# A change to a kernel

A Trainium2 kernel in raw Bass. Each change is traced through the code before it is run; then its result is given, and at the end why.

## The inputs

From the reference program:

~~~python
D_MODEL = 1024
BATCH = 1
SEQ = 256
DEPTH = 2
HEAD_DIM = 64
GRID_W = 64
Q_BLOCK = 128
EPS = 1e-6
NEG_BIG = -1e30
F_MIN = 1e-6
A_HEADS = 6
A_KV_HEADS = 2
ROPE_THETA = 10000.0
B_HEADS = 4
B_KEY_DIM = 64
B_CHUNK = 64
C_HEADS = 6
C_KV_HEADS = 2
C_BRANCHES = ((128, 1), (512, 4), (2048, 16))
D_FF = 2816
CONV_W = 3
A_W = A_HEADS * HEAD_DIM
B_W = B_HEADS * HEAD_DIM
B_K = B_HEADS * B_KEY_DIM
C_W = C_HEADS * HEAD_DIM
MIX_W = A_W + B_W + C_W
SPLITS = (A_W, A_KV_HEADS * HEAD_DIM, A_KV_HEADS * HEAD_DIM,
          B_K, B_K, B_K, B_W, B_W,
          C_W, C_KV_HEADS * HEAD_DIM, C_KV_HEADS * HEAD_DIM)
IN_W = sum(SPLITS)
CONV_CH = 512
CONV_K = 3
FOX_HEADS = 8
FOX_WIDTH = FOX_HEADS * HEAD_DIM
EVEN_IN = 3 * CONV_CH + 3 * FOX_WIDTH + FOX_HEADS
NSA_GROUPS = 4
NSA_HPG = 4
NSA_HEADS = NSA_GROUPS * NSA_HPG
NSA_WIDTH = NSA_HEADS * HEAD_DIM
NSA_KV = NSA_GROUPS * HEAD_DIM
CMP_LEN = 32
CMP_STRIDE = 16
SLC_LEN = 64
SLC_TOPN = 16
WINDOW = 512
SLC_QCHUNK = 16
def setup_inputs(seed=0):
    out = dict(first_inputs(seed))
    for name, value in second_inputs(seed + 1).items():
        if name != "x":
            out[name + "_2"] = value
    return out
def setup_inputs(seed=0):
    import zlib
    import numpy as np
    out = dict(_drawn_inputs(seed))
    spreads = {}
    factors = {'norm_g': 4.089,
     'a_q_norm': 8.0,
     'a_k_norm': 8.0,
     'b_out_norm': 8.0,
     'c_q_norm': 8.0,
     'c_k_norm': 8.0,
     'conv_b': 5.767,
     'ada_b_2': 5.015,
     'norm_g_2': 2.739,
     'even_q_g_2': 56.248,
     'even_k_g_2': 56.525,
     'odd_b_gate_2': 64.0,
     'odd_q_g_2': 47.817,
     'odd_k_g_2': 43.206,
     'odd_cmp_pos_2': 50.295,
     'rel_table_2': 26.28,
     'even_b_f_2': 30.912,
     'odd_cmp_w1_2': 3.312,
     'odd_cmp_w2_2': 2.738,
     'peer_w_q_2': 3.102,
     'peer_keys_2': 3.149,
     'peer_u_2': 3.807,
     'peer_v_2': 3.122}
    for name, (base, spread) in spreads.items():
        noise = np.random.default_rng([zlib.crc32(name.encode()), seed]).standard_normal(out[name].shape)
        drawn = base * np.exp(spread * noise) if base else spread * noise
        out[name] = jnp.asarray(drawn.astype(out[name].dtype))
    for name, factor in factors.items():
        out[name] = (out[name] * factor).astype(out[name].dtype)
    return out
~~~

## The kernel

This version passes the check below. Parts that the changes do not touch are left out, as marked.

~~~python
import math
from contextlib import ExitStack
import numpy as np
import concourse.bass as bass
from concourse import mybir
F32 = mybir.dt.float32
BF16 = mybir.dt.bfloat16
U32 = mybir.dt.uint32
ALU = mybir.AluOpType
ACT = mybir.ActivationFunctionType
AX = mybir.AxisListType
P = 128
D = 1024
T = 256
HD = 64
DC = D // P
TT = T // P
DEPTH = 2
# ... lines 19 to 22 left out
FC = FF // P
GRID_W = 64
SCALE = HD ** -0.5
UNIT = 1024
RING = 8
ADA_RING = 4
ADA = 6 * DC
N_CMP, CMP_LEN, CMP_STRIDE = 15, 32, 16
NSA_H, REL_BUCKETS, REL_MAX = 16, 32, 128
# ... lines 32 to 35 left out
PH, NK, TOPK = 8, 128, 16
U_IN, U_OUT, U_UP, U_DOWN = 22, DC, 2 * FC, FC
# ... lines 38 to 42 left out
B_PEER = (B_FOX + U_FOX + U_PQ, B_FOX + U_FOX + U_PQ + 2 * NK + U_NSA + U_PQ)
B_NSA = B_PEER[0] + 2 * NK
# ... lines 45 to 50 stand in the diff
        for name, k in (("ng1", DC), ("ng2", DC), ("cw0", 2 * FC), ("cw1", 2 * FC), ("cw2", 2 * FC), ("cb", 2 * FC),
                        ("aq", 1), ("ak", 1), ("cq", 1), ("ck_lo", 1), ("ck_hi", 1), ("bo", 1), ("lb", 4)):
# ... lines 53 to 60 left out
        at[name] = n
        n += k
    return at, n
# ... lines 64 to 71 stand in the diff
N_ALIBI, N_LM, N_CAUSAL = 6 * 384, 7 * P, 384
def constants():
# ... lines 74 to 79 left out
    rot = np.zeros((P, P))
# ... lines 81 to 127 left out
    one = np.zeros((REL_BUCKETS + 1, 2 * T), np.float32)
    for k in range(REL_BUCKETS):
        one[k] = (b == k) & (n >= 0)
    one[REL_BUCKETS] = n < 0
# ... lines 132 to 141 left out
def lay_out(x):
    A = np.asarray
# ... lines 144 to 187 left out
        at, cols = r * (REL_BUCKETS + 1), slice(r * NSA_H, (r + 1) * NSA_H)
# ... lines 189 to 205 left out
        rows = g["w_out"][l].reshape(16, HD, D)
# ... lines 207 to 239 left out
    rows = g["odd_w_out_2"][0].reshape(16, HD, D)
# ... lines 241 to 251 left out
    out["small"] = np.ascontiguousarray(np.concatenate([bd[0], bd[1], keys[0].reshape(P, -1), keys[1].reshape(P, -1)], 1))
    u = g["peer_u_2"].reshape(DEPTH, NK, NK, DC, P)
# ... lines 254 to 259 stand in the diff
    with ctx:
        sb = lambda name, shape, dt=F32: ctx.enter_context(nc.sbuf_tensor(name, shape, dt))
        sems = {}
        def sem(name):
            if name not in sems:
                sems[name] = ctx.enter_context(nc.semaphore(name))
            return sems[name]
# ... lines 267 to 273 stand in the diff
        std = sb("std", [P, T])
        rstd = sb("rstd", [P, T])
# ... lines 276 to 281 left out
        extra = sb("extra", [P, 2 * UNIT])
        arena = sb("arena", [P, 128 * T])
        top = [0]
        def place(*shape):
            n = int(np.prod(shape))
            v = arena[:, top[0]:top[0] + n]
            top[0] += n
            assert top[0] <= 128 * T, top[0]
            if len(shape) == 1:
                return v
            names = "abcde"[:len(shape)]
            return v.rearrange(f"p ({' '.join(names)}) -> p {' '.join(names)}", **dict(zip(names[1:], shape[1:])))
        const = lambda name: consts[:, CONST[name][0]:CONST[name][1]]
        ident, ones, blk, rot = const("ident"), const("ones"), const("blk"), const("rot")
        cos, sin, iota, half, lvl = const("cos"), const("sin"), const("iota"), const("half"), const("lvl")
        sel8 = const("sel8").rearrange("p (h m) -> p h m", h=8)
        cmask = const("cmask").rearrange("p (t n) -> p t n", t=TT)
# ... lines 299 to 314 left out
        after_levels, top[0] = top[0], levels
# ... lines 316 to 321 left out
        top[0] = after_levels
# ... lines 323 to 336 left out
        top[0] = mixers
# ... lines 338 to 340 left out
        top[0] = levels
        ada_first = [place(D) for _ in range(6)]
        top[0] = mixers
        ada_first += [place(D) for _ in range(10)]
        assert len(ada_first) == 16
        late_row = hT[:, 0:4].rearrange("p c t -> p (c t)")
        late_junk = hT[:, 4:8].rearrange("p c t -> p (c t)")
        ada_slot = lambda n: ada_first[n] if n < 16 else (ada[:, n % 4] if n % 4 < 2 else extra[:, (n % 2) * D:(n % 2 + 1) * D])
        top[0] = mixers
# ... lines 350 to 355 left out
        top[0] = mixers
# ... lines 357 to 362 left out
        top[0] = 0
        relc = place(2 * T + REL_W)
        bias = place(NSA_H, T)
# ... lines 366 to 372 left out
        kzc = place(2, 2, N_CMP)
        gates = place(TT, 48)
# ... lines 375 to 409 stand in the diff
        gate_banks = [[lev[k][:, :] for k in range(2)], [four[:, 1024 * k:1024 * (k + 1)] for k in range(2)]]
        S = lambda u: lev[0][:, 512 * (u % 2):512 * (u % 2) + 512].rearrange("p (h k) -> p h k", h=2)
# ... lines 412 to 457 left out
        freed = lambda *j: (sem(f"freed{job[j] % 4}"), job[j] // 4 + 1)
# ... lines 459 to 476 left out
        def nsa_units():
            us = []
            for c in range(8):
                g2, j = c // 4, c % 4
                for t in range(TT):
                    for br in range(2):
                        at = (8 * g2 + j) * 3 + 1 + br
# ... lines 484 to 492 left out
        ADA_TURNS = [[24] + [2] * FC + [6] * 4, [0] + [2] * (FC - 4) + [0] * 8]
# ... lines 494 to 499 stand in the diff
            def seq(ins, signal=chain, value=None):
                if value is None:
                    n[signal] = n.get(signal, 0) + 1
                    ins.then_inc(sem(signal), 1)
                    eng.wait_ge(sem(signal), n[signal])
                else:
                    ins.then_inc(signal, 1)
                    eng.wait_ge(signal, value)
            return seq
        @ex.sync
        def _(sp):
# ... lines 511 to 523 left out
            def load_unit(src, u):
                if u >= RING:
                    sp.wait_ge(sem("units_used"), u - RING + 1)
                sp.dma_start(ring[:, u % RING].rearrange("p c n -> p (c n)"), src)\
                    .then_inc(sem(f"unit_in{u % RING}"), 16)
            load_ada(4)
            sp.dma_start(xT[:, :, :], io["xT_in"]).then_inc(sem("x_in"), 16)
            sp.dma_start(consts[:, 0:FIRST], io["consts"][:, 0:FIRST]).then_inc(sem("ones_in"), 16)
            load_ada(12)
            for l in range(DEPTH):
                turns = iter(ADA_TURNS[l][1:])
# ... lines 535 to 541 stand in the diff
                        sp.dma_start(crow[:, 1], io["c_rows"][:, 1]).then_inc(sem("c2_in"), 16)
                    if k == U_IN + 5:
                        load_ada(ADA_TURNS[l][0])
                    at = k - (U_IN + U_OUT)
# ... lines 546 to 551 left out
            def load_experts(p):
                late = io["ada"][3].rearrange("(g k) p n -> g k p n", k=RING)
                def groups_of(side, g0, g1, beside=False):
                    base = B_PEER[p] + side * NK
                    groups = io[("peer_u", "peer_v")[side]][p].rearrange("(g k) p n -> g k p n", k=RING)[g0:g1]
                    with sp.Fori(0, g1 - g0) as g:
                        for k in range(RING):
# ... lines 559 to 562 left out
                            if beside:
                                sp.wait_ge(sem("late_used"), g * RING + (k + 1))
                                sp.dma_start(extra[:, (k % 2) * D:(k % 2 + 1) * D].rearrange("p (o n) -> p o n", o=1),
                                             late[bass.ds(g, 1), k].rearrange("o p n -> p o n"))\
                                    .then_inc(sem(f"late_in{k % 2}"), 16)
                groups_of(0, 0, NG)
                if p:
# ... lines 570 to 576 stand in the diff
            sp.dma_start(w2bd[:, :, :].rearrange("p a m -> p (a m)"), io["small"][:, 0:2 * P]).then_inc(sem("w2_in"), 16)
# ... lines 578 to 583 left out
                    sp.wait_ge(sem("sums_y"), 1)
# ... lines 585 to 592 left out
        def _(pe):
# ... lines 594 to 703 left out
                    pe.wait_ge(sem("consts_in"), 16)
# ... lines 705 to 766 left out
            def scores_of_keys(p):
# ... lines 768 to 773 left out
                for k in range(8):
# ... lines 775 to 777 left out
                    for j in range(2):
                        h = 2 * (k % 4) + j
                        mm(b[:, j * T:(j + 1) * T], qP[:, h, (k // 4) * P:(k // 4 + 1) * P], keysb[:, :],
                           signal=filled("ps", p, k)[0] if j else None)
            def experts(p):
# ... lines 783 to 816 stand in the diff
                        mm_(lev[t][:, o * P:(o + 1) * P], chosen[:, t, o].rearrange("p h r -> p (h r)"), ident,
# ... lines 818 to 847 stand in the diff
                ins = nc.tensor.matmul(o, lhsT, rhs, start=True, stop=True)
                if signal is not None:
                    ins.then_inc(signal, 1)
# ... lines 851 to 974 left out
        def _(act):
            seq = counter(act, "act_chain")
            A = nc.scalar.activation
            def wait(*sv):
                act.wait_ge(*sv)
            def norm(o):
                A(tiny[:, :], epsc[:, :], ACT.Sqrt).then_inc(sem("act_free"), 1)
# ... lines 982 to 1042 left out
            def experts(p):
# ... lines 1044 to 1047 left out
                for k in range(8):
                    wait(*filled("ps", p, k))
                    A(sP[:, k // 4, 2 * (k % 4):2 * (k % 4) + 2], bank_of("ps", p, k)[:, :]
# ... lines 1051 to 1075 stand in the diff
            wait(sem("params_in"), 16)
# ... lines 1077 to 1083 left out
                    A(crow[:, 1], crow[:, 1], ACT.Silu).then_inc(sem("c_silu"), 1)
# ... lines 1085 to 1169 left out
                    A(v[:, :, hh, hh * HD:(hh + 1) * HD], src, ACT.Copy).then_inc(signal if hh and signal else sem("act_free"), 1)
# ... lines 1171 to 1280 left out
        def _(pool):
            G = nc.gpsimd
            seq = counter(pool, "pool_chain")
            def attention(name, us, u0):
                for k in range(len(us)):
# ... lines 1286 to 1289 left out
                    for hh in range(2):
                        ins = G.tensor_scalar(dg[:, u % 4, hh], ident, rinv[:, u % 4, hh:hh + 1], None, ALU.mult)
                        ins.then_inc(sem("diag_ready") if hh else sem("diag_half"), 1)
            pool.wait_ge(sem("consts_in"), 16)
            for l in range(DEPTH):
                for k in range(8):
                    pool.wait_ge(sem("decays"), (l * 8 + k + 1) * 4)
                    pool.wait_ge(sem("keys_ready"), l + 1)
                    G.tensor_tensor(ek[:, k % 2], ek[:, k % 2], fk, ALU.mult).then_inc(sem("keys_decayed"), 1)
                attention(("att", l), units_of(l), l * NATT)
                for k in range(FC):
                    g = l * FC + k
# ... lines 1302 to 1325 stand in the diff
            seq = counter(dve, "dve_chain")
            def wait(*sv):
                dve.wait_ge(*sv)
            ada_n = [0]
            def do_ada(k):
                for _ in range(min(k, EARLY - ada_n[0])):
# ... lines 1332 to 1336 left out
                    if n == DEPTH * ADA:
                        wait(sem("c_silu"), 2)
                    l, ch = n // ADA, n % ADA
                    seq(V.tensor_tensor_reduce(out=junk, in0=ada_slot(n), in1=crow[:, l // DEPTH], scale=1.0,
# ... lines 1341 to 1355 stand in the diff
                for w in range(2):
                    if a <= 3 * w + 1 < b:
                        g = col(f"ng{w + 1}", l, 0, DC) if l < DEPTH else col("png", None, ((l - DEPTH) * 2 + w) * DC, DC)
                        seq(V.tensor_scalar(gscale[:, l, w], mod[:, l, 3 * w + 1], 1.0, None, ALU.add))
                        seq(V.tensor_tensor(gscale[:, l, w], gscale[:, l, w], g, ALU.mult))
# ... lines 1361 to 1436 left out
            wait(sem("c_silu"), 1)
# ... lines 1438 to 1446 left out
                    wait(sem("consts_in"), 16)
# ... lines 1448 to 1488 left out
                        seq(V.tensor_tensor(r2, bank_of("rot", l, i)[:, :].rearrange("p (a t) -> p a t", a=2), bc(sin), ALU.mult),
                            freed("rot", l, i)[0], freed("rot", l, i)[1])
# ... lines 1491 to 1559 left out
            def k_norms(dst, raw, rs, lo, hi):
                for hh, g in enumerate((lo, hi)):
                    last = V.scalar_tensor_tensor(out=dst[:, :, hh], in0=raw, scalar=g, in1=rs, op0=ALU.mult, op1=ALU.mult)
# ... lines 1563 to 1610 stand in the diff
                seq(V.tensor_tensor(chT[:, 3], chT[:, 2], chT[:, 4], ALU.subtract))
                seq(V.tensor_copy(chT[:, 2], part_b))
                seq(V.tensor_copy(part_b, chT[:, 3]))
# ... lines 1614 to 1654 stand in the diff
                                           scalar=mod[:, 2 + p, 5, c:c + 1], in1=xT[:, c], op0=ALU.mult, op1=ALU.add)\
                        .then_inc(sem("x_ready" if c % 2 else "x_half"), 1)
                dve.wait_ge(sem("x_ready"), 4 * (6 + 2 * p))
            norm(4)
# ... lines 1659 to 1664 stand in the diff
            R8 = slice(0, 8)
# ... lines 1666 to 1752 left out
            dve.sem_inc(sem("vN_ready"), 1)
            attention(("attN",), nsa_units(), N0)
            residual(("nsaout",), 3, 2)
# ... lines 1756 to 1762 stand in the diff
    arrays = lay_out(inputs)
    nc = bacc.Bacc("TRN2", target_bir_lowering=False, num_devices=1)
    io = {n: nc.dram_tensor("in_" + n, arrays[n].shape, F32, kind="ExternalInput").ap() for n in INPUTS}
# ... lines 1766 to 1769 left out
~~~

## The check

Each version is built for the chip and then run in the instruction-level simulator with its race detector on. The run must end, and the outputs must be finite and agree with the reference within bounds. A version can fail by a data race, a semaphore race, a deadlock, NaN or inf, wrong values, a read of memory that it has not written, or a refusal by the build. The simulator fills memory that was never written with NaN and refuses most reads of bytes that still belong to an earlier tile.

## Change 1, to the kernel above

~~~diff
--- before.py
+++ after.py
@@ -45,6 +45,13 @@
 FOX_ORDER = (6, 7, 8, 9, 12, 0, 1, 2, 3, 4, 5, 10, 11)
 NSA_ORDER = (0, 1, 2, "w1", 3, 4, 5, 6, 7, 8, 10, 9)
 NG = NK // RING
+NS = 64
+ND = T - NS
+SLOTS = P // NS
+NR = PH * TOPK // SLOTS
+ROWS = 4
+GATES = ND // 4
+GPG = GATES // (NG // 2)
 def columns():
     at, n = {}, 0
     for l in range(DEPTH):
@@ -64,8 +71,8 @@
 COL, N_COL = columns()
 CONST = {}
 _n = 0
-for _name, _k in (("ident", P), ("ones", P), ("blk", P), ("rot", P), ("cos", T), ("sin", T), ("iota", P),
-                  ("half", 2), ("lvl", 8), ("sel8", 8 * P), ("cmask", 2 * N_CMP), ("vmask", 8)):
+for _name, _k in (("ident", P), ("ones", P), ("blk", P), ("iota", P), ("half", 2), ("lvl", 8),
+                  ("cmask", 2 * N_CMP), ("vmask", 8), ("rot", P), ("cos", T), ("sin", T), ("sel8", 8 * P)):
     CONST[_name] = (_n, _n + _k)
     _n += _k
 N_CONST = _n
@@ -254,6 +261,10 @@
     out["peer_u"] = np.ascontiguousarray(u.transpose(0, 2, 4, 3, 1)).reshape(DEPTH, NK, P, UNIT)
     v = g["peer_v_2"].reshape(DEPTH, NK, NK, D)
     out["peer_v"] = np.ascontiguousarray(v.transpose(0, 2, 1, 3))
+    rows = np.empty((DEPTH, NK, NK, 2, D), f32)
+    rows[:, :, :, 0] = g["peer_u_2"].reshape(DEPTH, NK, NK, D).transpose(0, 2, 1, 3)
+    rows[:, :, :, 1] = out["peer_v"]
+    out["peer_rows"] = rows.reshape(DEPTH * NK * NK, 2 * D)
     return out
 def build(nc, io, out):
     ctx = ExitStack()
@@ -267,7 +278,8 @@
         ring = sb("ring", [P, RING, DC, P])
         xT = sb("xT", [P, DC, T])
         hT = sb("hT", [P, DC, T])
-        consts = sb("consts", [P, N_CONST])
+        SPENT = CONST["rot"][0]
+        consts = sb("consts", [P, SPENT + 2 * D])
         params = sb("params", [P, N_COL])
         mod = sb("mod", [P, 2 * DEPTH, 6, DC])
         gscale = sb("gscale", [P, 2 * DEPTH, 2, DC])
@@ -375,35 +387,44 @@
         cmx, csm = place(TT, NSA_H), place(TT, NSA_H)
         vrep = place(2, P)
         assert top[0] <= common
-        acts = arena[:, :].rearrange("p (j t) -> p j t", t=T)
-        acts_g = arena[:, :].rearrange("p (g k t) -> p g k t", k=RING, t=T)
-        top[0] = NK // 2 * T
+        acts = arena[:, 0:NK * ND].rearrange("p (j t) -> p j t", t=ND)
+        acts_g = arena[:, 0:NK * ND].rearrange("p (g k t) -> p g k t", k=RING, t=ND)
+        rows = arena[:, NK * ND:NK * ND + ROWS * 2 * D].rearrange("p (b x) -> p b x", b=ROWS)
+        top[0] = NK // 2 * ND
         qP = place(PH, T)
+        cand = qP.rearrange("p h t -> p (h t)").rearrange("p (h a b) -> p h a b", h=PH, a=TOPK)
         sP = place(TT, PH, 2, NK)
         wk = place(T)
         sv = place(TT, PH, 2, TOPK)
         siu = place(TT, PH, 2, TOPK).bitcast(U32)
         sif = place(TT, PH, 2, TOPK)
-        cand = place(PH, TOPK, TOPK)
         cvv = place(TT, PH, TOPK)
         ciu = place(TT, PH, TOPK).bitcast(U32)
         cau = place(TT, 2, PH, TOPK).bitcast(U32)
         caf = place(TT, 2, PH, TOPK)
         hit = place(PH * TOPK, TOPK)
         chosen = place(TT, 3, PH, TOPK)
-        gsum = place(TT, PH)
-        chT = sb("chT", [P, 5, T])
+        assert top[0] <= NK * ND
+        gsum = sb("gsum", [P, TT, PH])
+        chT = sb("chT", [P, 5, ND])
         keysb = sb("keysb", [P, 2 * NK])
         w2bd = sb("w2bd", [P, 2, P])
-        turn = sb("turn", [P, 2, 4])
         zero = sb("zero", [P, P])
+        fold = sb("fold", [P, NS])
+        xn = consts[:, SPENT:SPENT + D]
+        ysum = consts[:, SPENT + D:SPENT + 2 * D]
+        eid = keysb[:, 0:NR].bitcast(U32)
+        row_gate = keysb[:, NR:2 * NR]
+        row_act = keysb[:, 2 * NR:3 * NR]
+        row_w = keysb[:, 3 * NR:4 * NR]
+        dist = [b[:, 0:2 * P].bitcast(BF16).rearrange("p (t x) -> p t x", t=4) for b in (std, rstd)]
         HALF = NK // 2
         PARTS = 3
         extra_b = extra[:, :].bitcast(BF16)
         hot_r = extra_b[:, 0:8 * P].rearrange("p (b t x) -> p b t x", b=2, t=4)
         hot_c = extra_b[:, 8 * P:8 * P + 8 * PARTS * HALF].rearrange("p (b t s x) -> p b t s x", b=2, t=4, s=PARTS)
-        part_b = extra_b[:, 3072:3072 + T]
-        gate_of = extra[:, 1664:1664 + 4 * HALF].rearrange("p (t j) -> p t j", t=4)
+        part_b = extra_b[:, 3072:3072 + ND]
+        gate_of = extra[:, 1536:1536 + 8 * HALF].rearrange("p (b j t) -> p b j t", b=2, t=4)
         lev = [ctx.enter_context(nc.psum_tensor(f"lev{i}", [P, 1024], F32)) for i in range(2)]
         four = ctx.enter_context(nc.psum_tensor("banks", [P, 2048], F32))
         banks = [four[:, 512 * i:512 * (i + 1)] for i in range(4)]
@@ -494,6 +515,10 @@
         EARLY = 3 * ADA
         FIRST = CONST["ones"][1]
         LATE = NG - ADA // RING
+        EARLY_ROWS = 24
+        dots = lambda n: min(NR, 1 + n // 2) if n else 0
+        sums_by = lambda n: n - dots(n)
+        row_steps = lambda step: EARLY_ROWS + step - step // 3
         ex = ctx.enter_context(nc.Block())
         def counter(eng, chain):
             n = {}
@@ -535,7 +560,7 @@
                 for k in range(U_LAYER):
                     load_unit(io["stream_first"][l * U_LAYER + k], l * U_LAYER + k)
                     if l == 0 and k == 1:
-                        sp.dma_start(consts[:, FIRST:], io["consts"][:, FIRST:]).then_inc(sem("consts_in"), 16)
+                        sp.dma_start(consts[:, FIRST:N_CONST], io["consts"][:, FIRST:]).then_inc(sem("consts_in"), 16)
                     if l == 0 and k == RING - 1:
                         sp.dma_start(mixc, io["mixer_consts"]).then_inc(sem("mixc_in"), 16)
                     if l == 0 and k == RING:
@@ -570,7 +595,7 @@
                     groups_of(1, 0, NG)
                 else:
                     groups_of(1, 0, LATE)
-                    sp.wait_ge(sem("gates_used"), 2 * (T // 4) + 2)
+                    sp.wait_ge(sem("gates_used"), 2 * GATES)
                     sp.dma_start(late_row, io["c_rows"][:, 1]).then_inc(sem("late_row_in"), 16)
                     groups_of(1, LATE, NG, True)
             sp.dma_start(keysb[:, :], io["small"][:, 2 * P:4 * P]).then_inc(sem("keys_in"), 16)
@@ -783,34 +808,42 @@
                 base = B_PEER[p]
                 for k in range(4):
                     pe.wait_ge(*freed("ps", p, 4 + k))
+                for c in range(DC):
+                    mm_(lev[0][:, c * P:(c + 1) * P], hT[:, c, 0:NS].unsqueeze(1).broadcast_to([P, SLOTS, NS]), ident,
+                        sem("xn_filled") if c == DC - 1 else None)
                 def gates_of(half, g, k):
-                    q = (2 * p + half) * (T // 4) + k
-                    g8 = (g - (NG // 2 if half == 0 else 0)) * RING
-                    pe.wait_ge(sem("hot_rows"), g8 + (q + 1))
-                    pe.wait_ge(sem("hot_cols"), g8 + (q + 1))
-                    pe.wait_ge(sem("gates_used"), g8 + (q + 1))
+                    q = (2 * p + half) * GATES + k
+                    pe.wait_ge(sem("hot_rows"), g * GPG + (q + 1))
+                    pe.wait_ge(sem("hot_cols"), g * GPG + (q + 1))
+                    pe.wait_ge(sem("gates_summed"), g * GPG + (q + 1))
                     for t in range(4):
                         ins = nc.tensor.matmul(gate_banks[half][k % 2][:, t * 256:t * 256 + PARTS * HALF],
                                                hot_r[:, k % 2, t], hot_c[:, k % 2, t].rearrange("p s x -> p (s x)"),
                                                start=True, stop=True)
                     ins.then_inc(sem("gates_filled"), 1)
                 def inputs(g0, g1, gates):
-                    with pe.Fori(g0, g1) as g:
+                    with pe.Fori(0, g1 - g0) as g:
                         for k in range(RING):
-                            u = base + k
-                            if gates:
+                            u = base + g0 * RING + k
+                            if gates and k < GPG:
                                 gates_of(0, g, k)
                             pe.wait_ge(sem(f"unit_in{u % RING}"), g * 16 + 16 * (u // RING + 1))
                             if k % 2 == 0:
-                                pe.wait_ge(sem("act_freed"), g * 4 + (p * 4 * NG + k // 2 + 1))
+                                pe.wait_ge(sem("act_freed"), g * 4 + ((p * NG + g0) * 4 + k // 2 + 1))
                             for c in range(DC):
-                                ins = nc.tensor.matmul(banks[k // 2][:, (k % 2) * T:(k % 2 + 1) * T],
-                                                       ring[:, u % RING, c], hT[:, c], start=c == 0, stop=c == DC - 1)
+                                ins = nc.tensor.matmul(banks[k // 2][:, (k % 2) * ND:(k % 2 + 1) * ND],
+                                                       ring[:, u % RING, c], hT[:, c, NS:T], start=c == 0, stop=c == DC - 1)
                                 if c == 0:
                                     ins.then_inc(sem("units_used"), 1)
                                 if c == DC - 1 and k % 2:
                                     ins.then_inc(sem("act_filled"), 1)
-                inputs(0, NG // 2, False)
+                inputs(0, 4, False)
+                pe.wait_ge(sem("chosen"), p * TT + 1)
+                mm_(lev[1][:, 0:3 * P], ident[:, 0:NS].unsqueeze(1).broadcast_to([P, SLOTS, NS]),
+                    chosen[:, 0].rearrange("p o h r -> p (o h r)"), sem("rows_chosen"))
+                inputs(4, NG // 2, False)
+                pe.wait_ge(sem("xn_ready"), 2 * (p + 1))
+                pe.wait_ge(sem("eid_ready"), p + 1)
                 for t in range(TT):
                     pe.wait_ge(sem("chosen"), p * TT + t + 1)
                     for o in range(3):
@@ -818,30 +851,33 @@
                             sem("chosen_filled") if o == 2 else None)
                 pe.wait_ge(sem("chosen_T"), (p + 1) * TT)
                 inputs(NG // 2, NG, True)
-                pe.wait_ge(sem("gates_used"), (2 * p + 1) * (T // 4) + 2)
+                pe.wait_ge(sem("gates_used"), (2 * p + 1) * GATES)
                 pe.wait_ge(sem("act_freed"), (p + 1) * 4 * NG + 4)
                 for b in range(4):
                     nc.tensor.matmul(lev[b // 2][:, (b % 2) * 512:(b % 2 + 1) * 512], zero[:, :], consts[:, 0:512],
                                      start=True, stop=True)
                 base2 = B_PEER[p] + NK
                 def outputs(g0, g1, gates):
-                    with pe.Fori(g0, g1) as g:
+                    with pe.Fori(0, g1 - g0) as g:
                         for k in range(RING):
-                            u = base2 + k
-                            if gates:
+                            u = base2 + g0 * RING + k
+                            if gates and k < GPG:
                                 gates_of(1, g, k)
                             pe.wait_ge(sem(f"unit_in{u % RING}"), g * 16 + 16 * (u // RING + 1))
                             for c in range(DC):
-                                ins = nc.tensor.matmul(lev[c // 4][:, (c % 4) * T:(c % 4 + 1) * T], ring[:, u % RING, c],
-                                                       acts_g[:, bass.ds(g, 1), k], start=False, stop=True,
+                                ins = nc.tensor.matmul(lev[c // 4][:, (c % 4) * T + NS:(c % 4 + 1) * T], ring[:, u % RING, c],
+                                                       acts_g[:, g0:g1][:, bass.ds(g, 1), k], start=False, stop=True,
                                                        skip_group_check=True)
                                 if c == 0:
                                     ins.then_inc(sem("units_used"), 1)
                 outputs(0, NG // 2, True)
-                pe.wait_ge(sem("gates_used"), (2 * p + 2) * (T // 4) + 2)
+                pe.wait_ge(sem("gates_used"), (2 * p + 2) * GATES)
                 outputs(NG // 2, NG, False)
-                nc.tensor.matmul(lev[1][:, 512:1024], zero[:, :], consts[:, 0:512], start=False, stop=True,
-                                 skip_group_check=True).then_inc(sem("sums_y"), 1)
+                pe.wait_ge(sem("rows_used"), (p + 1) * NR)
+                for c in range(DC):
+                    ins = nc.tensor.matmul(lev[c // 4][:, (c % 4) * T:(c % 4) * T + NS], ysum[:, c * P:(c + 1) * P], fold[:, :],
+                                           start=False, stop=True, skip_group_check=True)
+                ins.then_inc(sem("sums_y"), 1)
                 state["unit"] += 2 * NK
                 state["pending"] = False
             def mm_(o, lhsT, rhs, signal=None):
@@ -1051,25 +1087,70 @@
                       .rearrange("p (h s k) -> p h s k", h=2, s=2), ACT.Copy).then_inc(freed("ps", p, k)[0], 1)
                 if p == 0:
                     act.sem_inc(sem("act_freed"), 4)
+                wait(sem("xn_filled"), p + 1)
+                for i in range(2):
+                    A(xn[:, 512 * i:512 * (i + 1)], lev[0][:, 512 * i:512 * (i + 1)], ACT.Copy).then_inc(sem("xn_ready"), 1)
                 def gelu(g0, g1):
                     with act.Fori(g0, g1) as g:
                         for k in range(4):
                             act.wait_ge(sem("act_filled"), g * 4 + (p * 4 * NG + k + 1))
-                            A(acts_g[:, bass.ds(g, 1), 2 * k:2 * k + 2], banks[k][:, :]
+                            A(acts_g[:, bass.ds(g, 1), 2 * k:2 * k + 2], banks[k][:, 0:2 * ND]
                               .rearrange("p (o a t) -> p o a t", o=1, a=2), ACT.Gelu_apprx_tanh).then_inc(sem("act_freed"), 1)
-                gelu(0, NG // 2 - 2)
-                for t in range(TT):
+                def gelu_of(g, k):
+                    act.wait_ge(sem("act_filled"), (p * NG + g) * 4 + k + 1)
+                    A(acts_g[:, g, 2 * k:2 * k + 2], banks[k][:, 0:2 * ND].rearrange("p (a t) -> p a t", a=2),
+                      ACT.Gelu_apprx_tanh).then_inc(sem("act_freed"), 1)
+                def exp_of(t):
                     wait(sem("gate_diff"), p * TT + t + 1)
                     A(chosen[:, t, 2], chosen[:, t, 2], ACT.Exp).then_inc(sem("gate_exp"), 1)
-                gelu(NG // 2 - 2, NG // 2)
+                def weights(k0, k1):
+                    for k in range(k0, k1):
+                        wait(sem("dotted"), p * NR + k + 1)
+                        A(row_act[:, k:k + 1], row_act[:, k:k + 1], ACT.Gelu_apprx_tanh).then_inc(sem("row_gelu"), 1)
+                        wait(sem("row_gelu"), p * NR + k + 1)
+                        A(row_w[:, k:k + 1], row_act[:, k:k + 1], ACT.Copy, scale=row_gate[:, k:k + 1]).then_inc(sem("weighted"), 1)
+                def hot_rows_of(step):
+                    n = 2 * p * GATES + step
+                    q = step % GATES
+                    if n >= 2:
+                        wait(sem("gates_filled"), n - 1)
+                    for t in range(4):
+                        A(dist[q % 2][:, t], iota, ACT.Abs, bias=chT[:, 0, 4 * q + t:4 * q + t + 1])\
+                            .then_inc(sem("row_dist" if t == 3 else "act_free"), 1)
+                    wait(sem("row_dist"), n + 1)
+                    A(hot_r[:, q % 2], dist[q % 2], ACT.Relu, bias=ones[:, 0:1], scale=-1.0).then_inc(sem("hot_rows"), 1)
+                gelu(0, 2)
+                exp_of(0)
+                gelu(2, 6)
+                exp_of(1)
+                early = dots(EARLY_ROWS)
+                for j in range(8):
+                    gelu_of(6 + j // 4, j % 4)
+                    weights(j * early // 8, (j + 1) * early // 8)
                 for t in range(TT):
                     wait(sem("chosen_filled"), p * TT + t + 1)
-                    A(chT[:, 0:3, t * P:(t + 1) * P], lev[t][:, 0:3 * P].rearrange("p (o q) -> p o q", o=3), ACT.Copy)\
-                        .then_inc(sem("chosen_T"), 1)
-                gelu(NG // 2, NG)
+                    of, at = (slice(NS, P), slice(0, P - NS)) if t == 0 else (slice(0, P), slice(P - NS, ND))
+                    src = lev[t][:, 0:3 * P].rearrange("p (o q) -> p o q", o=3)
+                    A(chT[:, 0, at], src[:, 0, of], ACT.Copy, scale=-1.0).then_inc(sem("act_free"), 1)
+                    A(chT[:, 1:3, at], src[:, 1:3, of], ACT.Copy).then_inc(sem("chosen_T"), 1)
+                wait(sem("chosen_T"), (p + 1) * TT)
+                hot_rows_of(0)
+                hot_rows_of(1)
+                for step in range(2 * GATES):
+                    if step + 2 < 2 * GATES:
+                        hot_rows_of(step + 2)
+                    if step < GATES:
+                        g, k = step // GPG, step % GPG
+                        for j in range(k * 4 // GPG, (k + 1) * 4 // GPG):
+                            gelu_of(NG // 2 + g, j)
+                    if step:
+                        weights(dots(row_steps(step - 1)), dots(row_steps(step)))
+                after = row_steps(2 * GATES)
+                weights(dots(row_steps(2 * GATES - 1)), dots(after + 16))
                 if p == 0:
                     wait(sem("late_row_in"), 16)
                     A(late_row, late_row, ACT.Silu).then_inc(sem("c_silu"), 1)
+                weights(dots(after + 16), NR)
             wait(sem("eps_set"), 1)
             wait(sem("c_in"), 16)
             seq(A(crow[:, 0], crow[:, 0], ACT.Silu), "c_silu")
@@ -1302,24 +1383,18 @@
                     pool.wait_ge(sem("a_silu"), g + 1)
                     G.tensor_tensor(zT[:, k], sa[:, g % 2], cv[:, g % 4, 1], ALU.mult).then_inc(sem("z_ready"), 1)
             attention(("attF",), fox_units(), F0)
-            def hot_rows(p):
-                pool.wait_ge(sem("chosen_T"), (p + 1) * TT)
-                rows = chT[:, 0].rearrange("p (g k t) -> p g k t", k=2, t=4)
-                for half in range(2):
-                    q = (2 * p + half) * (T // 4)
-                    with pool.Fori(0, T // 8) as g:
-                        for k in range(2):
-                            pool.wait_ge(sem("gates_used"), g * 2 + (q + k + 1))
-                            pool.sem_inc(sem("pool_step"), 1)
-                            G.tensor_copy(turn[:, k:k + 1], rows[:, bass.ds(g, 1), k]).then_inc(sem("turn"), 1)
-                            pool.wait_ge(sem("turn"), g * 2 + (q + k + 1))
-                            pool.sem_inc(sem("pool_step"), 1)
-                            for t in range(4):
-                                ins = G.tensor_scalar(hot_r[:, k, t], iota, turn[:, k, t:t + 1], None, ALU.is_equal)
-                            ins.then_inc(sem("hot_rows"), 1)
-            hot_rows(0)
+            def fetch_rows(p):
+                pool.wait_ge(sem("eid_ready"), p + 1)
+                for k in range(NR):
+                    n = p * NR + k
+                    if n >= ROWS:
+                        pool.wait_ge(sem("rows_used"), n - ROWS + 1)
+                    G.indirect_dma_start(out=rows[:, k % ROWS], out_offset=None, in_=io["peer_rows"],
+                                         in_offset=bass.IndirectOffsetOnAxis(ap=eid[:, k:k + 1], axis=0))\
+                        .then_inc(sem(f"rows_in{k % ROWS}"), 16)
+            fetch_rows(0)
             attention(("attN",), nsa_units(), N0)
-            hot_rows(1)
+            fetch_rows(1)
         @ex.vector
         def _(dve):
             V = nc.vector
@@ -1341,15 +1416,11 @@
                                                scalar=0.0, op0=ALU.mult, op1=ALU.add,
                                                accum_out=mod[:, l, ch // DC, ch % DC:ch % DC + 1]), "ada_used")
                     ada_n[0] += 1
-            def late_ada():
-                dve.sem_inc(sem("late_used"), 2)
-                wait(sem("c_silu"), 3)
-                for n in range(ADA):
-                    wait(sem(f"late_in{n % 2}"), 16 * (n // 2 + 1))
-                    seq(V.tensor_tensor_reduce(out=late_junk, in0=extra[:, (n % 2) * D:(n % 2 + 1) * D], in1=late_row,
-                                               scale=1.0, scalar=0.0, op0=ALU.mult, op1=ALU.add,
-                                               accum_out=mod[:, 3, n // DC, n % DC:n % DC + 1]), sem("late_used"), n + 3)
-                mods(3, 0, 6)
+            def late_ada(n):
+                wait(sem(f"late_in{n % 2}"), 16 * (n // 2 + 1))
+                seq(V.tensor_tensor_reduce(out=late_junk, in0=extra[:, (n % 2) * D:(n % 2 + 1) * D], in1=late_row,
+                                           scale=1.0, scalar=0.0, op0=ALU.mult, op1=ALU.add,
+                                           accum_out=mod[:, 3, n // DC, n % DC:n % DC + 1]), sem("late_used"), n + 3)
             def mods(l, a, b):
                 m = mod[:, l, a:b]
                 seq(V.tensor_tensor(m, m, col("bada", l, a * DC, (b - a) * DC).rearrange("p (a c) -> p a c", c=DC), ALU.add))
@@ -1563,48 +1634,74 @@
                     if hh == 0:
                         seq(last)
                 return last
-            def choose(p):
-                for t in range(TT):
-                    wait(*freed("ps", p, 4 * t + 3))
-                    for h in range(PH):
-                        for s in range(2):
-                            x, v, i = sP[:, t, h, s], sv[:, t, h, s], siu[:, t, h, s]
-                            seq(V.max(v[:, 0:8], x))
-                            seq(V.max_index(i[:, 0:8], v[:, 0:8], x))
-                            seq(V.match_replace(wk[:, 0:NK], v[:, 0:8], x, -3e38))
-                            seq(V.max(v[:, 8:16], wk[:, 0:NK]))
-                            seq(V.max_index(i[:, 8:16], v[:, 8:16], wk[:, 0:NK]))
-                    flat = lambda a: a.rearrange("p h s r -> p (h s r)")
-                    seq(V.tensor_copy(flat(sif[:, t]), flat(siu[:, t])))
-                    seq(V.tensor_tensor(cand, sv[:, t, :, 0].unsqueeze(3).broadcast_to([P, PH, TOPK, TOPK]),
-                                        sv[:, t, :, 1].unsqueeze(2).broadcast_to([P, PH, TOPK, TOPK]), ALU.add))
-                    for h in range(PH):
-                        x, v, i = cand[:, h].rearrange("p a b -> p (a b)"), cvv[:, t, h], ciu[:, t, h]
+            def choose(p, t):
+                wait(*freed("ps", p, 4 * t + 3))
+                for h in range(PH):
+                    for s in range(2):
+                        x, v, i = sP[:, t, h, s], sv[:, t, h, s], siu[:, t, h, s]
                         seq(V.max(v[:, 0:8], x))
                         seq(V.max_index(i[:, 0:8], v[:, 0:8], x))
-                        seq(V.match_replace(wk, v[:, 0:8], x, -3e38))
-                        seq(V.max(v[:, 8:16], wk))
-                        seq(V.max_index(i[:, 8:16], v[:, 8:16], wk))
-                    g = chosen[:, t, 2]
-                    seq(V.tensor_tensor(g, cvv[:, t], cvv[:, t, :, 0:1].broadcast_to([P, PH, TOPK]), ALU.subtract), "gate_diff")
-                    seq(V.tensor_scalar(cau[:, t, 0], ciu[:, t], 4, None, ALU.logical_shift_right))
-                    seq(V.tensor_scalar(cau[:, t, 1], ciu[:, t], 15, None, ALU.bitwise_and))
-                    seq(V.tensor_copy(caf[:, t], cau[:, t]))
-                    for s in range(2):
-                        at = caf[:, t, s].rearrange("p h r -> p (h r)").unsqueeze(2).broadcast_to([P, PH * TOPK, TOPK])
-                        io16 = iota[:, 0:TOPK].unsqueeze(1).broadcast_to([P, PH * TOPK, TOPK])
-                        seq(V.tensor_tensor(hit, io16, at, ALU.is_equal))
-                        h4 = hit.rearrange("p (h r) a -> p h r a", h=PH)
-                        seq(V.tensor_tensor(h4, h4, sif[:, t, :, s].unsqueeze(2).broadcast_to([P, PH, TOPK, TOPK]), ALU.mult))
-                        seq(V.tensor_reduce(chosen[:, t, s].rearrange("p h r -> p (h r)"), hit, AX.X, ALU.add))
-                for t in range(TT):
-                    g = chosen[:, t, 2]
-                    wait(sem("gate_exp"), p * TT + t + 1)
-                    seq(V.tensor_reduce(gsum[:, t], g, AX.X, ALU.add))
-                    seq(V.reciprocal(gsum[:, t], gsum[:, t]))
-                    seq(V.tensor_tensor(g, g, gsum[:, t].unsqueeze(2).broadcast_to([P, PH, TOPK]), ALU.mult), "chosen")
+                        seq(V.match_replace(wk[:, 0:NK], v[:, 0:8], x, -3e38))
+                        seq(V.max(v[:, 8:16], wk[:, 0:NK]))
+                        seq(V.max_index(i[:, 8:16], v[:, 8:16], wk[:, 0:NK]))
+                flat = lambda a: a.rearrange("p h s r -> p (h s r)")
+                seq(V.tensor_copy(flat(sif[:, t]), flat(siu[:, t])))
+                if t == 1:
+                    expert_rows(p)
+                seq(V.tensor_tensor(cand, sv[:, t, :, 0].unsqueeze(3).broadcast_to([P, PH, TOPK, TOPK]),
+                                    sv[:, t, :, 1].unsqueeze(2).broadcast_to([P, PH, TOPK, TOPK]), ALU.add))
+                for h in range(PH):
+                    x, v, i = cand[:, h].rearrange("p a b -> p (a b)"), cvv[:, t, h], ciu[:, t, h]
+                    seq(V.max(v[:, 0:8], x))
+                    seq(V.max_index(i[:, 0:8], v[:, 0:8], x))
+                    seq(V.match_replace(wk, v[:, 0:8], x, -3e38))
+                    seq(V.max(v[:, 8:16], wk))
+                    seq(V.max_index(i[:, 8:16], v[:, 8:16], wk))
+                g = chosen[:, t, 2]
+                seq(V.tensor_tensor(g, cvv[:, t], cvv[:, t, :, 0:1].broadcast_to([P, PH, TOPK]), ALU.subtract), "gate_diff")
+                seq(V.tensor_scalar(cau[:, t, 0], ciu[:, t], 4, None, ALU.logical_shift_right))
+                seq(V.tensor_scalar(cau[:, t, 1], ciu[:, t], 15, None, ALU.bitwise_and))
+                seq(V.tensor_copy(caf[:, t], cau[:, t]))
+                for s in range(2):
+                    at = caf[:, t, s].rearrange("p h r -> p (h r)").unsqueeze(2).broadcast_to([P, PH * TOPK, TOPK])
+                    io16 = iota[:, 0:TOPK].unsqueeze(1).broadcast_to([P, PH * TOPK, TOPK])
+                    seq(V.tensor_tensor(hit, io16, at, ALU.is_equal))
+                    h4 = hit.rearrange("p (h r) a -> p h r a", h=PH)
+                    seq(V.tensor_tensor(h4, h4, sif[:, t, :, s].unsqueeze(2).broadcast_to([P, PH, TOPK, TOPK]), ALU.mult))
+                    seq(V.tensor_reduce(chosen[:, t, s].rearrange("p h r -> p (h r)"), hit, AX.X, ALU.add))
+                wait(sem("gate_exp"), p * TT + t + 1)
+                seq(V.tensor_reduce(gsum[:, t], g, AX.X, ALU.add))
+                seq(V.reciprocal(gsum[:, t], gsum[:, t]))
+                seq(V.tensor_tensor(g, g, gsum[:, t].unsqueeze(2).broadcast_to([P, PH, TOPK]), ALU.mult), "chosen")
+            def expert_rows(p):
+                wait(sem("rows_chosen"), p + 1)
+                for i in range(SLOTS):
+                    R, C = slice(i * NS, (i + 1) * NS), i * NR
+                    seq(V.scalar_tensor_tensor(out=row_w[R], in0=lev[1][R, P + C:P + C + NR], scalar=float(NK),
+                                               in1=lev[1][R, C:C + NR], op0=ALU.mult, op1=ALU.add))
+                    seq(V.tensor_copy(row_gate[R], lev[1][R, 2 * P + C:2 * P + C + NR]))
+                seq(V.tensor_scalar(eid, row_w, float(p * NK * NK), None, ALU.add), "eid_ready")
+            def row_ops(p, n0, n1):
+                for n in range(n0, n1):
+                    if dots(n + 1) > dots(n):
+                        k = dots(n)
+                        wait(sem(f"rows_in{k % ROWS}"), 16 * ((p * NR + k) // ROWS + 1))
+                        u = rows[:, k % ROWS, 0:D]
+                        V.tensor_tensor_reduce(out=u, in0=u, in1=xn, scale=1.0, scalar=0.0, op0=ALU.mult, op1=ALU.add,
+                                               accum_out=row_act[:, k:k + 1]).then_inc(sem("dotted"), 1)
+                    else:
+                        k = sums_by(n)
+                        wait(sem("weighted"), p * NR + k + 1)
+                        if p * NR + k:
+                            wait(sem("rows_used"), p * NR + k)
+                        V.scalar_tensor_tensor(out=ysum, in0=rows[:, k % ROWS, D:2 * D], scalar=row_w[:, k:k + 1], in1=ysum,
+                                               op0=ALU.mult, op1=ALU.add).then_inc(sem("rows_used"), 1)
             def experts(p):
-                choose(p)
+                seq(V.memset(ysum, 0.0))
+                choose(p, 0)
+                choose(p, 1)
+                wait(sem("xn_ready"), 2 * (p + 1))
+                row_ops(p, 0, EARLY_ROWS)
                 wait(sem("chosen_T"), (p + 1) * TT)
                 seq(V.tensor_copy(part_b, chT[:, 2]))
                 seq(V.tensor_copy(chT[:, 4], part_b))
@@ -1614,41 +1711,51 @@
                 seq(V.tensor_copy(chT[:, 4], part_b))
                 seq(V.tensor_tensor(chT[:, 3], chT[:, 3], chT[:, 4], ALU.subtract))
                 if p == 0:
-                    dve.sem_inc(sem("gates_used"), 2)
-                odd = chT[:, :, 0:T - 8].rearrange("p o (g k t) -> p o g k t", k=2, t=4)
-                even = chT[:, :, 8:T].rearrange("p o (g k t) -> p o g k t", k=2, t=4)
-                for half in range(2):
-                    q = (2 * p + half) * (T // 4)
-                    by_token = arena[:, half * HALF * T:(half + 1) * HALF * T]\
-                        .rearrange("p (j g k t) -> p g k t j", j=HALF, k=2, t=4)
-                    def columns_of(k, of):
-                        for t in range(4):
-                            ins = V.scalar_tensor_tensor(
-                                out=hot_c[:, k, t], in0=iota[:, half * HALF:(half + 1) * HALF].unsqueeze(1).broadcast_to([P, PARTS, HALF]),
-                                scalar=of(1, 2, t), in1=of(2, 5, t).broadcast_to([P, PARTS, HALF]),
-                                op0=ALU.is_equal, op1=ALU.mult)
-                        ins.then_inc(sem("hot_cols"), 1)
-                    def weigh(k, dst, turn_no):
-                        dve.wait_ge(sem("gates_used"), turn_no + 1)
-                        dve.wait_ge(sem("gates_filled"), turn_no)
-                        V.tensor_reduce(gate_of, gate_banks[half][k].rearrange("p (t x) -> p t x", t=4)[:, :, 0:PARTS * HALF]
-                                        .rearrange("p t (s j) -> p t j s", s=PARTS), AX.X, ALU.add).then_inc(sem("gates_summed"), 1)
-                        dve.wait_ge(sem("gates_summed"), turn_no)
-                        V.tensor_tensor(dst, gate_of.unsqueeze(1), dst, ALU.mult).then_inc(sem("gates_used"), 1)
-                    wait(sem("act_freed"), 4 + p * 4 * NG + (half + 1) * 2 * NG)
-                    columns_of(0, lambda a, b, t: chT[:, a:b, t:t + 1] if b - a > 1 else chT[:, a, t:t + 1])
-                    with dve.Fori(0, T // 8 - 1) as g:
-                        dve.wait_ge(sem("gates_used"), g * 2 + (q + 2))
-                        columns_of(1, lambda a, b, t: odd[:, a:b, bass.ds(g, 1), 1, t] if b - a > 1 else odd[:, a, bass.ds(g, 1), 1, t])
-                        weigh(0, by_token[:, bass.ds(g, 1), 0], g * 2 + (q + 1))
-                        dve.wait_ge(sem("gates_used"), g * 2 + (q + 3))
-                        columns_of(0, lambda a, b, t: even[:, a:b, bass.ds(g, 1), 0, t] if b - a > 1 else even[:, a, bass.ds(g, 1), 0, t])
-                        weigh(1, by_token[:, bass.ds(g, 1), 1], g * 2 + (q + 2))
-                    columns_of(1, lambda a, b, t: chT[:, a:b, T - 4 + t:T - 3 + t] if b - a > 1 else chT[:, a, T - 4 + t:T - 3 + t])
-                    weigh(0, by_token[:, T // 8 - 1:T // 8, 0], q + T // 4 - 1)
-                    weigh(1, by_token[:, T // 8 - 1:T // 8, 1], q + T // 4)
+                    dve.sem_inc(sem("gates_summed"), 2)
+                def columns_of(step):
+                    n = 2 * p * GATES + step
+                    half, q = step // GATES, step % GATES
+                    if n >= 2:
+                        wait(sem("gates_filled"), n - 1)
+                    for t in range(4):
+                        at = 4 * q + t
+                        ins = V.scalar_tensor_tensor(
+                            out=hot_c[:, q % 2, t], in0=iota[:, half * HALF:(half + 1) * HALF].unsqueeze(1).broadcast_to([P, PARTS, HALF]),
+                            scalar=chT[:, 1, at:at + 1], in1=chT[:, 2:5, at:at + 1].broadcast_to([P, PARTS, HALF]),
+                            op0=ALU.is_equal, op1=ALU.mult)
+                    ins.then_inc(sem("hot_cols"), 1)
+                def weigh(step):
+                    n = 2 * p * GATES + step
+                    half, q = step // GATES, step % GATES
+                    dst = acts[:, half * HALF:(half + 1) * HALF, 4 * q:4 * q + 4]
+                    wait(sem("gates_filled"), n + 1)
+                    if n >= 2:
+                        wait(sem("gates_used"), n - 1)
+                    V.tensor_reduce(gate_of[:, q % 2], gate_banks[half][q % 2].rearrange("p (t x) -> p t x", t=4)[:, :, 0:PARTS * HALF]
+                                    .rearrange("p t (s j) -> p j t s", s=PARTS), AX.X, ALU.add).then_inc(sem("gates_summed"), 1)
+                    wait(sem("gates_summed"), n + 3)
+                    V.tensor_tensor(dst, gate_of[:, q % 2], dst, ALU.mult).then_inc(sem("gates_used"), 1)
+                columns_of(0)
+                for step in range(2 * GATES):
+                    if step % GATES == 0:
+                        wait(sem("act_freed"), 4 + p * 4 * NG + (step // GATES + 1) * 2 * NG)
+                    if step + 1 < 2 * GATES:
+                        columns_of(step + 1)
+                    weigh(step)
+                    row_ops(p, row_steps(step), row_steps(step + 1))
+                at = row_steps(2 * GATES)
+                row_ops(p, at, at + 16)
+                at += 16
                 if p == 0:
-                    late_ada()
+                    dve.sem_inc(sem("late_used"), 2)
+                    wait(sem("c_silu"), 3)
+                    for n in range(ADA):
+                        late_ada(n)
+                        m = at + (n + 1) // 2
+                        row_ops(p, min(at + n // 2, 2 * NR), min(m, 2 * NR))
+                    mods(3, 0, 6)
+                else:
+                    row_ops(p, at, 2 * NR)
                 wait(sem("sums_y"), p + 1)
                 for c in range(DC):
                     V.scalar_tensor_tensor(out=xT[:, c], in0=lev[c // 4][:, (c % 4) * T:(c % 4 + 1) * T],
@@ -1659,6 +1766,7 @@
             seq(V.memset(fzero, 0.0))
             seq(V.memset(cum, 0.0))
             seq(V.memset(zero[:, :], 0.0))
+            seq(V.tensor_tensor(fold[:, :], ident[:, 0:NS], ident[:, NS:2 * NS], ALU.add))
             seq(V.memset(vF, 0.0), "vF_zero")
             pair = lambda b: b[:, :].rearrange("p (a t) -> p a t", a=2)
             wait(*filled("fin", 12))
@@ -1756,7 +1864,7 @@
             norm(7)
             experts(1)
 INPUTS = ("xT_in", "params", "consts", "mixer_consts", "rel", "c_rows", "ada", "small",
-          "stream_first", "stream_fox", "stream_nsa", "peer_u", "peer_v")
+          "stream_first", "stream_fox", "stream_nsa", "peer_u", "peer_v", "peer_rows")
 def kernel(**inputs):
     from concourse import bacc
     from concourse.bass_utils import run_bass_kernel_spmd
~~~

### Trace

1. The hunks, in order.
 - Constants: NS=64, ND=192, SLOTS=2, NR=64, ROWS=4, GATES=48, NG=16, GPG=6.
 - CONST reordered so that rot, cos, sin, sel8 come last; `consts` becomes SPENT+2048 wide, with `xn` and `ysum` over the tail.
 - `peer_rows` input of DEPTH·NK·NK rows.
 - Arena replaced: `acts` 24576 columns, `rows` after it, `cand` as a view of `qP`, `eid`/`row_*` over `keysb`, `dist` over `std`/`rstd`.
 - Schedules `dots`, `sums_by`, `row_steps`; SP's const load and `gates_used` wait.
 - PE: xn matmuls into lev[0], row matmul into lev[1], gates, outputs, final ysum fold.
 - ACT: xn copy, unrolled gelus, hot rows, weights.
 - Pool: indirect gathers instead of hot rows.
 - DVE: `choose(p, t)`, `expert_rows`, `row_ops`, unrolled gates, interleaved late ada, `fold`.

2. Constants. The tail is rot 128 + cos 256 + sin 256 + sel8 1024 = 1664, under 2048, so `consts[:, FIRST:N_CONST]` fits. The zeroing matmul reads `consts[:, 0:512]`, which is ident, ones, blk, iota, all loaded and untouched by xn. Any users of rot, cos, sin and sel8 after the first experts would stand in omitted lines; nothing printed shows one.

3. Arena. Workspaces start at 64·192=12288. Sizes: qP 2048, sP 4096, wk 256, sv/siu/sif 1536, cvv/ciu 512, cau/caf 1024, hit 2048, chosen 768. Sum 12288, ending exactly at 24576, so the new assert holds. `rows` takes 4·2048=8192 and ends at 32768, the arena's end. Gelus for g<8 write below 12288 and miss the workspaces.

4. The new alias `cand = qP...`. Who last reads qP, and who first writes cand? PE reads it in `mm(b[:, ...], qP[:, h, (k // 4) * P:...], keysb...)` for k=0..7; k=4..7 read the token columns 128..255 of every head. cand is all 2048 columns of qP, each head's 256 being one 16×16 block.

5. DVE's first write: `experts` does the ysum memset, then `choose(p, 0)`, which starts with `wait(*freed("ps", p, 4 * t + 3))`, at t=0 job k=3. ACT raises that semaphore after copying the k=3 bank. Does it cover PE's reads for k=4..7? `freed` names `freed{job % 4}`, count `job // 4 + 1`; ACT's copies for 4..7 come later, and PE's matmuls 4..7 need only banks freed by jobs 0..3. So the semaphore can be up while those matmuls are still to run.

6. Does another wait come between? At t=0 DVE runs the top-16 operations, each waiting on `dve_chain`, then `tensor_copy` of sif. `if t == 1: expert_rows(p)` is skipped, so its `rows_chosen` wait, which would follow PE's score matmuls, does not apply. Next is `tensor_tensor(cand, ...)`. The remaining waits, `gate_exp` and `xn_ready`, come afterwards. Thus cand's write at t=0 and PE's reads of qP for k=4..7 have no semaphore path. Before the change cand was its own `place(PH, TOPK, TOPK)`, so the k=3 wait sufficed. The eighty chained DVE operations only make real overlap unlikely; elapsed time is no order between independent engines.

7. `expert_rows` operands. `in0=lev[1][R, P + C:...]` and `in1=lev[1][R, C:...]` are both PSUM tensors in one VectorE instruction. The Trainium skill's PSUM page allows at most one PSUM tensor input; with two, the second reads as zeros and no error is reported. Then eid would be NK·column with the row part lost: wrong experts for the first 64 tokens. A builder that checked this would refuse it, but the page describes silence.

8. Expert index otherwise: `peer_rows` is laid out p, j, i, so p·16384 + column·128 + row is right. NR=64 per slot, two slots on partitions 0..63 and 64..127.

9. Row ring. n=0 and 1 are dots 0 and 1; n=2 is sum 0; n=25 is dot 13; n=125 is dot 63; n=126 and 127 are sums 62 and 63. Sum k comes three operations after dot k, so ACT's weight has time to arrive. Pool's gather n waits `rows_used` n-3, hence a slot is refilled only after its sum; each slot has its own `rows_in` semaphore with one transfer in flight. This ring holds.

10. Gates, possible cycle? PE gate q needs hot_rows q+1, hot_cols q+1, gates_summed q+1 with 2 seeded, so summing of q-2. ACT's hot row step+2 waits gates_filled step+1. DVE's column step+1 waits gates_filled step. At step 0 all are met; at step 7 (g=1, k=1) gelu j=0 needs units 0 and 1, which follow gates 6 and 7 on PE. Step 48 needs gates_used 48 and act_freed 68, both reached by the end of step 47's work. Late phase: row_steps(96)=88, then 16 operations to 104, then 24 across 48 late ada chunks to 128. No cycle appears.

11. PSUM reuse. `xn_ready` and `eid_ready` precede the chosen matmuls into lev[0] and lev[1]; `chosen_T` precedes the gates there; `gates_used` 48 precedes zeroing lev. Outputs write columns NS..T of each block and the fold writes 0..NS after `rows_used` 64. These are ordered.

12. Other aliases. part_b starts at fp32 column 1536 of extra, like gate_of, but both are DVE's and chained. hot_c ends at 1280. row_w in keysb is first written after `rows_chosen`, so after all score reads. The late DMA into extra waits on `late_used`, raised after the last weigh.

13. Ranking. The build is not shown to object to step 7's operands. During the run the unordered pair of steps 5 and 6 is met in `choose(0, 0)`, before `expert_rows` in `choose(0, 1)`, and is missing an edge on every schedule. Forecast: a data race on qP/cand between PE's score matmuls and DVE's candidate sums; the double PSUM read is the second fault, showing as wrong values or a refusal.

Verdict before the run: it fails with a data race (chance of passing: 10 in 100).

### Result

The version was refused by the build.

~~~text
AssertionError: matmul: the stationary operand (lhsT) lowers to [[2048, 128], [0, 2], [1, 64]], which must be a [K, M] pattern with exactly one free dimension (got 3 dims including the partition dim); slice or rearrange lhsT so its free dims merge (the compiler back end: "RHS AP can only have one free dimension")
  line 617, in build: @ex.tensor
  line 914, in _: experts(0)
  line 812, in experts: mm_(lev[0][:, c * P:(c + 1) * P], hT[:, c, 0:NS].unsqueeze(1).broadcast_to([P, SLOTS, NS]), ident,
  line 884, in mm_: ins = nc.tensor.matmul(o, lhsT, rhs, start=True, stop=True)
~~~

## Trying a fix

The message refuses lhsT [[2048, 128], [0, 2], [1, 64]]: `hT[:, c, 0:NS].unsqueeze(1).broadcast_to(...)` has two free dimensions, steps 0 and 1, which cannot merge. Change 1 added this stationary view, and the `rows_chosen` matmul repeats the slip with `ident[:, 0:NS]`. A repair can supply 128 contiguous stationary columns holding the 64 twice. No new SBUF is needed: ACT can stage the doubled tokens in `xn`, which it overwrites only after `xn_filled`; DVE can stage the doubled identity in `ysum`, readable after `chosen` and zeroed after `rows_chosen`. Both keep full-height PSUM outputs, unlike matmuls split by partition. The refusal hides the faults of steps 6 and 7, so the patch also orders `cand` behind job 7 and leaves one PSUM input per instruction in `expert_rows`.

~~~diff
--- before.py
+++ after.py
@@ -809,6 +809,7 @@
                 for k in range(4):
                     pe.wait_ge(*freed("ps", p, 4 + k))
+                pe.wait_ge(sem("xn_twinned"), p + 1)
                 for c in range(DC):
-                    mm_(lev[0][:, c * P:(c + 1) * P], hT[:, c, 0:NS].unsqueeze(1).broadcast_to([P, SLOTS, NS]), ident,
+                    mm_(lev[0][:, c * P:(c + 1) * P], xn[:, c * P:(c + 1) * P], ident,
                         sem("xn_filled") if c == DC - 1 else None)
                 def gates_of(half, g, k):
@@ -840,5 +841,5 @@
                 inputs(0, 4, False)
                 pe.wait_ge(sem("chosen"), p * TT + 1)
-                mm_(lev[1][:, 0:3 * P], ident[:, 0:NS].unsqueeze(1).broadcast_to([P, SLOTS, NS]),
+                mm_(lev[1][:, 0:3 * P], ysum[:, 0:P],
                     chosen[:, 0].rearrange("p o h r -> p (o h r)"), sem("rows_chosen"))
                 inputs(4, NG // 2, False)
@@ -1088,4 +1089,6 @@
                 if p == 0:
                     act.sem_inc(sem("act_freed"), 4)
+                A(xn.rearrange("p (c s t) -> p c s t", c=DC, s=SLOTS),
+                  hT[:, :, 0:NS].unsqueeze(2).broadcast_to([P, DC, SLOTS, NS]), ACT.Copy).then_inc(sem("xn_twinned"), 1)
                 wait(sem("xn_filled"), p + 1)
                 for i in range(2):
@@ -1647,4 +1650,5 @@
                 flat = lambda a: a.rearrange("p h s r -> p (h s r)")
                 seq(V.tensor_copy(flat(sif[:, t]), flat(siu[:, t])))
+                wait(*freed("ps", p, 7))
                 if t == 1:
                     expert_rows(p)
@@ -1678,6 +1682,7 @@
                 for i in range(SLOTS):
                     R, C = slice(i * NS, (i + 1) * NS), i * NR
+                    seq(V.tensor_copy(row_w[R], lev[1][R, C:C + NR]))
                     seq(V.scalar_tensor_tensor(out=row_w[R], in0=lev[1][R, P + C:P + C + NR], scalar=float(NK),
-                                               in1=lev[1][R, C:C + NR], op0=ALU.mult, op1=ALU.add))
+                                               in1=row_w[R], op0=ALU.mult, op1=ALU.add))
                     seq(V.tensor_copy(row_gate[R], lev[1][R, 2 * P + C:2 * P + C + NR]))
                 seq(V.tensor_scalar(eid, row_w, float(p * NK * NK), None, ALU.add), "eid_ready")
@@ -1698,7 +1703,9 @@
                                                op0=ALU.mult, op1=ALU.add).then_inc(sem("rows_used"), 1)
             def experts(p):
-                seq(V.memset(ysum, 0.0))
+                seq(V.tensor_copy(ysum[:, 0:P].rearrange("p (s t) -> p s t", s=SLOTS),
+                                  ident[:, 0:NS].unsqueeze(1).broadcast_to([P, SLOTS, NS])))
                 choose(p, 0)
                 choose(p, 1)
+                seq(V.memset(ysum, 0.0))
                 wait(sem("xn_ready"), 2 * (p + 1))
                 row_ops(p, 0, EARLY_ROWS)
~~~

Both stationary operands become 128 contiguous columns, so this refusal should go. `xn_twinned`, `xn_filled`, `chosen` and `rows_chosen` order the staging writes, PE reads and overwrites, and no SBUF is added. The wait on job 7 covers every score matmul before `cand` overwrites `qP`. The remaining risk is another fault behind the early refusal, in the indirect gathers, the activation forms or an alias whose users stand in left-out lines, together with one more semaphore. Chance of passing: 62 in 100.

The patched version passed the check.

The run confirms that the doubled stationary operands are legal once they are staged as contiguous columns; the patched version was not run on a chip. The patch cures that fault and keeps the change. The waits on job 7 and the split in `expert_rows` were not run alone, so that steps 6 and 7 had to be mended is not proven. The patch adds a staging copy of the tokens on ACT, one of the identity on DVE and a copy per slot in `expert_rows`, and `cand` can no longer be formed at t = 0 before all score banks are copied.

## Why change 1 failed

The rule that decides the case is the builder's, stated in its message: for these plain matmuls the stationary operand is a `[K, M]` pattern with exactly one free dimension, so a repeat with step 0 in front of a unit-step run is refused however well the values would fit. Before the change neither matmul existed, and the expert block passed plain slices such as `ring[:, u % RING, c]`, `hot_r[:, k % 2, t]` and `zero[:, :]` as `lhsT`. The build stopped at the token product, so a refusal of the row selection was never shown; the same rule covers it.

On a chip. The build refuses this version, so no program exists and nothing reaches a chip.

The trace in hindsight. No step visited the shape of the new `lhsT` operands. Step 1 says only "xn matmuls into lev[0], row matmul into lev[1]", and step 11 treats those matmuls for order alone. That a step-0 repeat in front of a unit-step run is legal as a stationary operand was assumed.

Step 7 checked VectorE operands but the same care was not given to TensorE. Step 13 ranked a run-time race first, although an illegal operand stops the build earlier.

The race of steps 5 and 6 follows from the printed waits, and the double PSUM read of step 7 from the Trainium skill's PSUM page. Neither was seen in a run. The patched version mends both together with the operands, so its pass does not show what either would have done alone.

Step 9 is off for two cases: sum 0 (n = 2) comes two operations after dot 0 (n = 0), and sum 63 (n = 127) two after dot 63 (n = 125); three holds for k = 1 to 62.

To carry over. When a change feeds a matmul a broadcast or other multi-dimensional view as `lhsT`, write out its step and count pairs: outside the DoubleRow perf modes, after merging, only one free dim may remain beside the partitions, so a step-0 repeat in front of a unit-step run is refused by this builder.
